# A change to a kernel

A Trainium2 kernel in raw Bass. Each change is traced through the code before it is run; then its result is given, and at the end why.

## The inputs

From the reference program:

~~~python
D_MODEL = 1024
BATCH = 1
SEQ = 256
DEPTH = 1
PLE_DIM = 256
D_POOL = 512
POOL_WINDOWS = (2, 4, 8, 16)
N_POOL_GROUPS = len(POOL_WINDOWS)
POOL_GROUP = D_POOL // N_POOL_GROUPS
D_ATTN = D_MODEL - D_POOL
N_HEADS = 8
HEAD_DIM = D_ATTN // N_HEADS
MOBA_BLOCK = 256
MOBA_TOPK = 3
Q_CHUNK = 32
NUM_BUCKETS = 32
MAX_DISTANCE = 128
D_FF = 2816
CONV_WIDTH = 3
EPS = 1e-6
D_IN = D_POOL + 3 * D_ATTN
DEPTH_2 = 2
CONV_WIDTH_2 = 512
CONV_K = 3
SWA_HEADS = 8
SWA_KV_HEADS = 2
SWA_HEAD_DIM = 64
WINDOW = 128
SWA_BLOCK = 128
GLA_HEADS = 4
GLA_DK = 64
GLA_DV = 128
GLA_GATE_RANK = 16
GLA_GATE_TAU = 16.0
GLA_CHUNK = 64
MLA_HEADS = 4
MLA_Q_RANK = 256
MLA_KV_RANK = 128
MLA_NOPE = 64
MLA_ROPE = 32
MLA_V = 128
MLA_BLOCK = 128
ROPE_THETA = 10000.0
D_FF_2 = ((-(-8 * D_MODEL // 3) + 255) // 256) * 256
ALPHA = (2.0 * DEPTH_2) ** 0.25
BETA = (8.0 * DEPTH_2) ** -0.25
LN_EPS = 1e-5
RMS_EPS = 1e-6
N_EVEN = (DEPTH_2 + 1) // 2
N_ODD = DEPTH_2 // 2
EVEN_IN = sum(EVEN_SPLITS)
def setup_inputs(seed=0):
    out = dict(first_inputs(seed))
    for name, value in second_inputs(seed + 1).items():
        if name != "x":
            out[name + "_2"] = value
    return out
def setup_inputs(seed=0):
    import zlib
    import numpy as np
    out = dict(_drawn_inputs(seed))
    spreads = {}
    factors = {'conv_b': 3.52,
     'ev_sinks_2': 8.0,
     'od_gla_w_gate_2': 3.902,
     'od_gla_b_gate_2': 8.0,
     'od_gla_norm_g_2': 8.0,
     'od_mla_q_norm_g_2': 8.0,
     'od_mla_kv_norm_g_2': 8.0}
    for name, (base, spread) in spreads.items():
        noise = np.random.default_rng([zlib.crc32(name.encode()), seed]).standard_normal(out[name].shape)
        drawn = base * np.exp(spread * noise) if base else spread * noise
        out[name] = __import__('jax').numpy.asarray(drawn.astype(out[name].dtype))
    for name, factor in factors.items():
        out[name] = (out[name] * factor).astype(out[name].dtype)
    return out
~~~

## The kernel

This version passes the check below. Parts that the changes do not touch are left out, as marked.

~~~python
from contextlib import ExitStack
import math
import numpy as np
import concourse.bass as bass
from concourse import mybir
F32 = mybir.dt.float32
F32R = mybir.dt.float32r
U8 = mybir.dt.uint8
ALU = mybir.AluOpType
ACT = mybir.ActivationFunctionType
AX_X = mybir.AxisListType.X
P = 128
SEQ = 256
D = 1024
NCH = D // P
PLE = 256
HEADS, DH = 8, 64
D_FF = 2816
NFF = D_FF // P
ALPHA = 4.0 ** 0.25
RMS_EPS, LN_EPS = 1e-6, 1e-5
BUCKETS, MAX_DISTANCE = 32, 128
GLA_H, GLA_CHUNK, GLA_TAU = 4, 64, 16.0
MLA_H, MLA_QK = 4, 96
NEG, LOWEST = -1e30, -3e38
UNIT = 1024
SLOTS = 6
# ... lines 28 to 58 left out
class Cursor:
    def __init__(self):
        self.n, self.turn, self.per = 0, None, 0
    def at(self, more=0):
        n = self.n + more
        return n if self.turn is None else self.turn * self.per + n
    def enter(self, turn, per):
        self.turn, self.per, self.start = turn, per, self.n
# ... lines 67 to 69 left out
class Chain:
    def __init__(self, eng, sem):
        self.eng, self.sem, self.count = eng, sem, Cursor()
    def done(self, ins):
        self.count.n += 1
        return ins.then_inc(self.sem, 1)
    def settle(self):
        self.eng.wait_ge(self.sem, self.count.at())
def build(nc, d, out):
    with ExitStack() as ctx:
        def sb(name, shape, dt=F32):
            return ctx.enter_context(nc.sbuf_tensor(name, shape, dt))
# ... lines 82 to 84 left out
        w_hi = sb("w_hi", [P, SLOTS, UNIT], F32R)
        w_lo = sb("w_lo", [P, SLOTS, UNIT], F32R)
        x_wide = sb("x", [P, NCH + NCH * SEQ])
        first_gain, x = x_wide[:, 0:NCH], x_wide[:, NCH:].rearrange("p (c t) -> p c t", c=NCH)
# ... lines 89 to 98 stand in the diff
        vtok = sb("vtok", [P, 2, 512])
        rinv = sb("rinv", [P, 512])
        tok_var = sb("tok_var", [P, 8])
# ... lines 102 to 108 left out
        bias = sb("bias", [P, HEADS, 384])
# ... lines 110 to 119 left out
        alpha_gain = sb("alpha_gain", [P, 8])
        alpha_shift = sb("alpha_shift", [P, 8])
# ... lines 122 to 142 left out
        h_fp, gate, conv, gate_n = (proj[:, i:i + 2, :] for i in (0, 2, 4, 6))
# ... lines 144 to 154 left out
        gained = sq[:, :, :].rearrange("p a b -> p (a b)").rearrange("p (t n) -> p t n", t=2)
        result = y[:, :, :].rearrange("p a b -> p (a b)").rearrange("p (t n) -> p t n", t=2)
        wide = bias[:, :, :].rearrange("p a b -> p (a b)")
# ... lines 158 to 164 left out
        names = """vec_loaded consts_loaded late_loaded pool_const table_ready table_copied table_stored bias_loaded
            pair_scored pair_read pair_shift pair_exp pair_scaled pair_turned pair_copied pair_summed v_turned
            head_loaded head_hi head_lo split_hi_done split_done units_done sq_ready sq_summed mean_done
            stat_done var_ready tok_rinv_ready spread_done x_chunk x_ready norm_hi operand_ready z_ready centred evac
            row_sq_ready row_var_ready last_loaded row_root_ready rows_dve rows_act rows_turned
            pooled pool_mixed mix_ready conv_done gate_act h_ready scaled
# ... lines 171 to 177 stand in the diff
        EV_IN, EV_EVEN, EV_ODD = 0, 14, 14 + 19
        x_loaded = [sem(f"x_loaded_{i}") for i in range(4)]
        STATISTICS = (2, 2, 2, 2, 4, 8, 2)
        x_mean_sb = x_sum[:, 1, :]
        def bank(b, a=0, n=512):
            return ps[:, b, a:a + n]
        def chunk(b, c):
            return ps[:, b, c * SEQ:c * SEQ + SEQ]
        def acc(c):
            return chunk(c // 2, c % 2)
        def pair(t, i):
# ... lines 189 to 194 stand in the diff
            return chunk(c // 2, c % 2) if c < 4 else chunk(2 + c % 4, 0)
        def odd_bank(c):
            return 4 + c if c < 2 else c % 4
        def bank2(b):
            return ps[:, b, :].rearrange("p (c t) -> p c t", c=2)
        def vcol(name, c, n=1):
            at = VEC[name] + c
            return vec[:, at:at + n]
        def fp(ap):
            return ap.bitcast(F32)
        def over(ap, n):
            return ap.unsqueeze(1).to_broadcast([ap.shape[0], n, ap.shape[1]])
# ... lines 207 to 217 left out
        def _(sp):
            sp.dma_start(x_wide[:, 0:NCH + 2 * SEQ], d["x_first"]).then_inc(x_loaded[0], 16)
            sp.dma_start(raw[:, 0, 0:512], d["stream"][0][:, 0:512]).then_inc(S["head_loaded"], 16)
            sp.dma_start(raw[:, 0, 512:], d["stream"][0][:, 512:]).then_inc(raw_loaded[0], 16)
            for i in range(1, 4):
                sp.dma_start(pair(x, i), d["x"][i - 1]).then_inc(x_loaded[i], 16)
# ... lines 224 to 230 left out
            with sp.Fori(1, rounds) as r:
                at = [sp.snap(r * SLOTS + s) for s in range(SLOTS)]
# ... lines 233 to 248 left out
        def _(pool):
            own = Chain(pool, S["x_own"])
            def chained(ins):
                own.done(ins)
                own.settle()
# ... lines 254 to 280 left out
            def chunk_passed(j):
                if j is not None:
                    pool.wait_ge(S["h_ready"], j)
            def sum_x(j=None):
                chunk_passed(j)
                chained(pool.tensor_tensor(x_sum[:], pair(x, 0), pair(x, 1), ALU.add))
                chained(pool.tensor_tensor(x_sum[:], x_sum[:], pair(x, 2), ALU.add))
                chunk_passed(j and j + 1)
                chained(pool.tensor_tensor(x_sum[:], x_sum[:], pair(x, 3), ALU.add))
                chained(pool.tensor_tensor(x_sum[:, 0, :], x_sum[:, 0, :], x_sum[:, 1, :], ALU.add))
                chained(pool.tensor_copy(sum_hi, x_sum[:, 0, :]))
                pool.tensor_tensor(sum_lo, x_sum[:, 0, :], fp(sum_hi), ALU.subtract).then_inc(S["x_summed"], 1)
            def centre_x(n):
                pool.wait_ge(S["x_mean_copied"], n)
# ... lines 295 to 310 stand in the diff
            norms = [0]
            row_roots(0)
            inverse_root(1)
            row_roots(1)
            pool.wait_ge(S["operand_ready"], 16)
# ... lines 316 to 322 stand in the diff
            norms[0] += 1
            inverse_root(4)
            pool.wait_ge(S["vop_lo"], 4)
            centre_x(3)
# ... lines 327 to 334 stand in the diff
        def _(pe):
            unit, sq_count, hidden, head_count = Cursor(), Cursor(), Cursor(), Cursor()
            def take():
                pe.wait_ge(S["split_done"], unit.at(1))
                return unit.n % SLOTS
            def given(last):
                last.then_inc(S["units_done"], 1)
                unit.n += 1
            def three(o, wh, wl, xh, xl, start, stop, **kw):
                pe.matmul(o, wh, xh, start=start, stop=False, **kw)
                pe.matmul(o, wh, xl, start=False, stop=False, **kw)
                return pe.matmul(o, wl, xh, start=False, stop=stop, **kw)
            def head_unit(i):
                def product(w, operand, c, k, start=False):
                    at = (2 * c + k) * P
# ... lines 350 to 373 left out
            def first_chunks(o, p, operand, hi=op_hi, lo=op_lo):
                outs = ((o, unit.n % SLOTS), (p, (unit.n + 1) % SLOTS))
                pe.wait_ge(S["split_done"], unit.at(2))
# ... lines 377 to 447 left out
            def row_part(ahead, xh, xl, t, last=False):
                pe.wait_ge(S["split_done"], unit.at(ahead + 1))
# ... lines 450 to 457 left out
                if last and t:
                    m.then_inc(S["units_done"], 2)
# ... lines 460 to 484 left out
            def mean_of_x(o):
                x_means[0] += 1
                x_sums[0] += 1
                pe.wait_ge(S["x_summed"], x_sums[0])
                pe.wait_ge(S["mean_rounded"], 1)
                pe.matmul(o, mean_r[:], sum_hi, start=True, stop=False)
                pe.matmul(o, mean_r[:], sum_lo, start=False, stop=True).then_inc(S["x_mean"], 1)
            x_means, x_sums = [0], [0]
            def mean_from_row(o):
                x_means[0] += 1
                pe.matmul(o, w_gate[:, 256:384], proj[0:33, 2, :], start=True, stop=True).then_inc(S["x_mean"], 1)
# ... lines 496 to 503 left out
            def square_mean(b, chunks=2):
                def src(c):
# ... lines 506 to 508 left out
                    return sq[:, c, :]
                token_means(b, [(0, 0, [lambda c=c: src(c) for c in (0, 1, 4)[:chunks]])])
            sums = [0]
            def spread(places):
                spreads[0] += 1
                pe.wait_ge(S["tok_rinv_ready"], spreads[0])
                for i, (col, b, at) in enumerate(places):
                    m = pe.transpose(bank(b, at, P), tok_rinv[:, col:col + 1].to_broadcast([P, P]), ident[:])
                m.then_inc(S["spread_done"], 1)
            spreads = [0]
            def add_residual():
                for c in range(NCH):
                    if c % 2 == 0:
                        pe.wait_ge(S["x_centred"], 12 + c // 2 + 1)
# ... lines 523 to 533 stand in the diff
                j, start, stat = hidden.n, 4 if shifted else 2, 0 if shifted else 4
                first_chunks(bank(start, 0, n), bank(start + 1, 0, n), operand, hi, lo)
                pe.wait_ge(S[free[0]], free[1])
                ahead = 1 if shifted else 0
                out_chunk(bank(6, 0, n), hi, lo, ks=range(ahead))
                square_mean(stat, 2 if shifted else 3)
                out_chunk(bank(6, 0, n), hi, lo, ks=range(ahead, ahead + 4))
                spread([(0, stat, SEQ), (1, stat, SEQ + P)])
                out_chunk(bank(6, 0, n), hi, lo, ks=range(ahead + 4, NCH))
                if not shifted:
                    pe.wait_ge(S["ple_evac"], 2)
                out_chunk(bank(7, 0, n), hi, lo)
                pe.wait_ge(S["rinv_copied"], scaled)
                down(0, j + 1, first=True)
# ... lines 548 to 570 stand in the diff
                    add_residual()
                    pe.wait_ge(S["h_ready"], j + NFF)
                    row_part(1, h_hi[:, 1, :], h_lo[:, 1, :], 0, last=True)
                    row_part(0, h_hi[:, 0, :], h_lo[:, 0, :], 1)
                    row_part(1, h_hi[:, 1, :], h_lo[:, 1, :], 1, last=True)
                else:
                    down(0, j + NFF - 1)
                    down(1, j + NFF, last=True)
                hidden.n += NFF
# ... lines 580 to 703 left out
            pe.wait_ge(S["x_mean_copied"], 1)
# ... lines 705 to 731 left out
            def span_pair(i):
# ... lines 733 to 737 left out
                for a in range(2):
                    for t in range(2):
                        at = 2 * i + (2 * t if i == 3 else 0)
                        both = spans[:, at:at + 2, :].rearrange("p l k -> p (l k)")
# ... lines 742 to 802 left out
            pe.wait_ge(S["vop_lo"], 4)
# ... lines 804 to 818 left out
            pe.wait_ge(S["x_mean_copied"], 3)
# ... lines 820 to 891 left out
            pe.wait_ge(S["x_mean_copied"], 3)
# ... lines 893 to 895 left out
        def _(act):
            own = Chain(act, S["act_step"])
            unit, split, head_count, hidden = (Cursor() for _ in range(4))
            def split_hi(between=None):
                s, turn = split.n % SLOTS, split.n // SLOTS
                act.wait_ge(raw_loaded[s], 16 * turn + 16 if split.turn is None else split.turn * 16 + (16 * turn + 16))
                if split.turn is not None or split.n >= SLOTS:
                    act.wait_ge(S["units_done"], split.at(1 - SLOTS))
# ... lines 904 to 914 left out
            def split_hi_by_half():
                act.wait_ge(S["head_loaded"], 16)
                act.activation(w_hi[:, 0, 0:512], raw[:, 0, 0:512], ACT.Copy).then_inc(S["head_hi"], 1)
                act.wait_ge(raw_loaded[0], 16)
                act.activation(w_hi[:, 0, 512:], raw[:, 0, 512:], ACT.Copy).then_inc(S["split_hi_done"], 1)
                split.n += 1
            def step(ahead=True, between=None):
                if ahead:
                    split_hi(between)
                unit.n += 1
            def unit_done():
                act.wait_ge(S["units_done"], unit.at())
# ... lines 927 to 933 left out
            def squares(i, src):
                act.activation(pair(sq, i), src, ACT.Square).then_inc(S["sq_ready"], 1)
# ... lines 936 to 944 left out
            def operand_piece(dst, src, ready, i):
                act.wait_ge(S[ready], seen[ready] + i + 1)
                act.activation(pair(dst, i), pair(src, i), ACT.Copy).then_inc(S["norm_hi"], 2)
            def operand_hi(src, gain=None):
                for c in range(NCH):
                    if gain is None:
                        act.wait_ge(S["x_chunk"], NCH + c + 1)
# ... lines 952 to 960 left out
            def normed_operand(gain, shift, layer):
                accs[0] += 3
                act.wait_ge(S["units_done"], unit.at(-2))
                act.activation(op_hi_wide[:, :, SEQ:], vcol(shift, layer * 8, 8).unsqueeze(2).to_broadcast([P, NCH, 2]),
                               ACT.Copy).then_inc(S["shift_hi"], 1)
# ... lines 966 to 974 left out
            def copy_mean(n, b=6):
                act.wait_ge(S["x_mean"], n)
                act.activation(x_mean_sb, chunk(b, 0), ACT.Copy).then_inc(S["x_mean_copied"], 1)
            def copy_out(dst, src, func=ACT.Copy, scale=1.0):
                act.activation(dst, src, func, scale=scale).then_inc(S["evac"], 1)
            def pair_exp(g, sink):
# ... lines 981 to 984 left out
                for b, cols in enumerate((slice(0, P), slice(P, 384))):
                    for e in range(2):
                        i = 2 * b + e
                        m = act.activation(pair_logit[:, r, e, cols], pair_logit[:, r, e, cols], ACT.Exp,
                                           bias=pair_stat[:, r, i:i + 1], accum_out=pair_stat[:, r, 4 + i:5 + i])
# ... lines 990 to 995 left out
            def pair_attention(g, values_ready, sink=False):
# ... lines 997 to 1010 left out
                    pair_copy(g + 2)
                step()
                step()
# ... lines 1014 to 1058 stand in the diff
                act.wait_ge(x_loaded[i], 16)
                for c in (2 * i, 2 * i + 1):
                    act.activation(op_hi[:, c, :], x[:, c, :], ACT.Copy, scale=first_gain[:, c:c + 1]
                                   ).then_inc(S["norm_hi"], 1)
# ... lines 1063 to 1066 left out
            for i in range(4):
                squares(i, pair(x, i))
            for c in range(16):
# ... lines 1070 to 1073 left out
                if c == 12:
# ... lines 1075 to 1077 left out
                    act.activation(p_hi[:], pt[:], ACT.Copy).then_inc(S["p_hi_done"], 1)
                    act.activation(mean_r[:], mean_w[:, 0, :], ACT.Copy).then_inc(S["mean_rounded"], 1)
            v_units = unit.n
            def moba_values_ready():
                act.wait_ge(S["units_done"], v_units)
# ... lines 1083 to 1100 left out
            for c in range(NCH):
                step()
                unit_done()
                act.activation(sq[:, c, :], chunk(gate_bank(c), 0), ACT.Sigmoid).then_inc(S["sig_done"], 1)
# ... lines 1105 to 1108 left out
            for c in range(18):
                step()
                unit_done()
                copy_out(proj[:, c, :] if c < 16 else (swa_k, swa_v)[c - 16], chunk(c % 4, 0),
                         scale=DH ** -0.5 if 12 <= c < 16 else 1.0)
                if c == 9:
                    copy_mean(1)
            def swa_values_ready():
                act.wait_ge(S["v_turned"], 1)
# ... lines 1118 to 1124 stand in the diff
                if i > 2:
                    act.wait_ge(S["faded"], i - 2)
                at = (i + 1) % 2 * P
                src = ps[:, 6:8, :].rearrange("p a (t k) -> p a t k", t=2)[:, :, :, at:at + P]
                act.activation(gee[:, i % 2, :].rearrange("p (a t k) -> p a t k", a=2, t=2), src, ACT.Exp,
                               scale=1.0 / GLA_TAU).then_inc(S["fade"], 1)
            def normed_x(i):
                act.wait_ge(S["x_scaled"], i + 1)
                for k in (2 * i, 2 * i + 1):
                    act.activation(x[:, k, :], sq[:, k, :], ACT.Identity, bias=vcol("ln_ffn_b", k),
                                   scale=vcol("ln_ffn_g", k)).then_inc(S["x_normed"], 1)
            def load_exp():
                act.activation(first[:], minus_half[:, 0:1], ACT.Exp)
            for c in range(10):
# ... lines 1139 to 1141 left out
                if c == 3:
# ... lines 1143 to 1147 left out
                    act.activation(soft, soft, ACT.Ln, bias=1.0).then_inc(S["softplus_done"], 1)
# ... lines 1149 to 1162 left out
                if c == 7:
                    for i in range(4):
                        act.wait_ge(S["x_normed"], 8 + 2 * i + 2)
                        act.activation(pair(mix_hi, i), pair(x, i), ACT.Copy).then_inc(S["vop_hi"], 1)
                if c == 8:
                    act.wait_ge(S["evac"], EV_ODD + 8)
                    own.done(act.activation(sq[:, 4:6, :], proj[:, 0:2, :], ACT.Square))
                    act.activation(sq[:, 6, :], proj[:, 3, :], ACT.Square).then_inc(S["mla_sq"], 1)
# ... lines 1171 to 1185 left out
            for b in range(2):
                m = act.activation(mq[0:64, 2 * b:2 * b + 2, :], ps[0:64, b, :].rearrange("p (c t) -> p c t", c=2), ACT.Copy,
                                   scale=MLA_QK ** -0.5)
# ... lines 1189 to 1194 left out
            for a in range(2):
                act.activation(pair(sq, a), bank2(2 + a), ACT.Square).then_inc(S["gla_sq"], 1)
# ... lines 1197 to 1199 left out
            for i in range(2):
                step()
                unit_done()
                act.activation(proj[:, 10 + i, :], chunk(7 - i, 0), ACT.Silu).then_inc(S["gr_done"], 1)
# ... lines 1204 to 1218 left out
            act.wait_ge(S["pair_summed"], 9)
            act.activation(mix_hi[:, 4:6, :], ps[:, 4:6, 0:SEQ], ACT.Copy).then_inc(S["mla_mix_hi"], 1)
            pair_copy(9)
# ... lines 1222 to 1228 stand in the diff
                               accum_out=row_sq[:, b:b + 1]).then_inc(S["row_sq_ready"], 1)
            assert unit.n == UNITS and split.n == UNITS, (unit.n, split.n)
        @block.vector
        def _(dve):
            own = Chain(dve, S["dve_step"])
            unit, split, stats, hidden, head_count, ln = (Cursor() for _ in range(6))
            hi_n, means = [0], [0]
            def split_lo():
                s = split.n % SLOTS
                dve.wait_ge(S["split_hi_done"], split.at(1))
                if centred(split.n):
                    m = dve.scalar_tensor_tensor(w_lo[:, s, :], raw[:, s, :], row_mean[:, s:s + 1], fp(w_hi[:, s, :]),
                                                 ALU.add, ALU.subtract)
                else:
                    m = dve.tensor_tensor(w_lo[:, s, :], raw[:, s, :], fp(w_hi[:, s, :]), ALU.subtract)
                m.then_inc(S["split_done"], 1)
                split.n += 1
            def split_lo_left():
                s = split.n % SLOTS
                dve.wait_ge(S["split_hi_done"], split.at(1))
# ... lines 1249 to 1262 left out
            def step(ahead=True):
                if ahead:
                    split_lo()
                unit.n += 1
            def unit_done():
                dve.wait_ge(S["units_done"], unit.at())
            def chained(ins):
                own.done(ins)
                own.settle()
# ... lines 1272 to 1292 left out
            def hand_statistic(b, eps):
# ... lines 1294 to 1298 left out
                dve.tensor_scalar(tok_var[:, 0:n], bank(b, 0, n), eps, None, ALU.add).then_inc(S["var_ready"], 1)
# ... lines 1300 to 1308 left out
            def post_norm(n, gain, eps, operand=None):
                def variance(t):
                    dve.wait_ge(S["row_sq_ready"], 4 * n + 2 * t + 2)
                    dve.tensor_scalar(row_var[:, t:t + 1], row_sq[:, 2 * t:2 * t + 1], row_sq[:, 2 * t + 1:2 * t + 2],
                                      eps(t), ALU.add, ALU.add).then_inc(S["row_var_ready"], 1)
# ... lines 1314 to 1344 left out
            def last_layer_norm(n):
                def piece(v, t, f):
                    return v[:, t, f * 512:f * 512 + 512]
                def variance(t):
                    dve.wait_ge(S["row_sq_ready"], 4 * n + 2 * t + 2)
                    dve.tensor_scalar(row_var[:, t:t + 1], row_sq[:, 2 * t:2 * t + 1], row_sq[:, 2 * t + 1:2 * t + 2],
                                      LN_EPS, ALU.add, ALU.add).then_inc(S["row_var_ready"], 1)
                def gain(t, f):
# ... lines 1353 to 1373 left out
            def layer_norm(gain, shift, layer, between=None):
                k = ln.n
                ln.n += 1
                dve.wait_ge(S["shift_hi"], k + 1)
# ... lines 1378 to 1382 left out
                dve.wait_ge(S["x_centred"], 4 * k + 4)
# ... lines 1384 to 1394 left out
            def put_mix(c, n, src, to_hi=mix_hi, to_lo=mix_lo):
                hi, lo = to_hi[:, c:c + n, :], to_lo[:, c:c + n, :]
                chained(dve.tensor_copy(hi, src))
                dve.tensor_tensor(lo, src, fp(hi), ALU.subtract).then_inc(S["mix_ready"], n)
            def sinks_of(g):
                at = VEC["sinks"] + g % 4
# ... lines 1401 to 1439 left out
            def pair_mix(g, turned):
# ... lines 1441 to 1445 left out
                dve.tensor_tensor(lo, src, fp(hi), ALU.subtract).then_inc(S["mix_ready"], 1)
# ... lines 1447 to 1470 left out
            def copy_rinv(b):
                rinvs[0] += 1
                dve.wait_ge(S["spread_done"], stats.n)
                dve.tensor_copy(rinv[:, 0:SEQ], chunk(b, 1)).then_inc(S["rinv_copied"], 1)
                dve.wait_ge(S["rinv_copied"], rinvs[0])
            rinvs = [0]
# ... lines 1477 to 1488 stand in the diff
                        eps = RMS_EPS if convolve else LN_EPS
                        hand_statistic(4 if convolve else 0, eps)
                        dve.wait_ge(S["tok_rinv_ready"], stats.n)
                        step()
                        copy_rinv(4 if convolve else 0)
                    for part in range(2):
                        if begins:
                            if part:
# ... lines 1497 to 1503 stand in the diff
                                chained(dve.tensor_tensor(g, chunk(up, 0), rinv[:, 0:SEQ], ALU.mult))
                                chained(dve.tensor_scalar(conv[:, c, :], g, wcol(2 * NFF, j), wcol(3 * NFF, j),
                                                          ALU.mult, ALU.add))
                                chained(dve.scalar_tensor_tensor(conv[:, c, 1:], g[:, 0:SEQ - 1], wcol(NFF, j),
                                                                 conv[:, c, 1:], ALU.mult, ALU.add))
                                dve.scalar_tensor_tensor(conv[:, c, 2:], g[:, 0:SEQ - 2], wcol(0, j), conv[:, c, 2:],
                                                         ALU.mult, ALU.add).then_inc(S["conv_done"], 1)
                            else:
                                own.done(dve.tensor_tensor(g, chunk(up, 0), rinv[:, 0:SEQ], ALU.mult))
                                dve.tensor_copy(shift_col[:, c:c + 1], bank(4 + 2 * c, SEQ, 1)
                                                ).then_inc(S["conv_done"], 1)
                    unit_done()
# ... lines 1516 to 1521 stand in the diff
                        chained(dve.scalar_tensor_tensor(h_fp[:, c, :], conv[:, c, :], bank(5 + 2 * c, SEQ, 1),
                                                         gate[:, c, :], ALU.add, ALU.mult))
                    chained(dve.tensor_copy(h_hi[:, c, :], h_fp[:, c, :]))
                    dve.tensor_tensor(h_lo[:, c, :], h_fp[:, c, :], fp(h_hi[:, c, :]), ALU.subtract
                                      ).then_inc(S["h_ready"], 1)
                    if begins:
                        split_lo()
                        if convolve:
# ... lines 1530 to 1556 stand in the diff
            for i in range(4):
                if i == 0:
                    split_lo_by_half()
# ... lines 1560 to 1563 left out
                for c in (2 * i, 2 * i + 1):
                    m = dve.scalar_tensor_tensor(op_lo[:, c, :], x[:, c, :], first_gain[:, c:c + 1], fp(op_hi[:, c, :]),
                                                 ALU.mult, ALU.subtract)
# ... lines 1567 to 1577 left out
            for c in range(16):
# ... lines 1579 to 1618 left out
                if c == 14:
                    dve.wait_ge(S["pool_mixed"], 1)
                    for g in range(4):
                        src = chunk(g // 2, g % 2)
                        chained(dve.tensor_scalar(mix_hi[:, g, :], src, vcol("pool_scale", g), None, ALU.mult))
                        dve.scalar_tensor_tensor(mix_lo[:, g, :], src, vcol("pool_scale", g), fp(mix_hi[:, g, :]),
                                                 ALU.mult, ALU.subtract).then_inc(S["mix_ready"], 1)
# ... lines 1626 to 1704 left out
            def scaled_x(i):
                dve.tensor_tensor(pair(sq, i), pair(y, i), over(rinv[:, 0:SEQ], 2), ALU.mult).then_inc(S["x_scaled"], 1)
            for c in range(10):
# ... lines 1708 to 1728 left out
                if c == 4:
                    dve.wait_ge(S["softplus_done"], 1)
                    dve.scalar_tensor_tensor(log_gate, bank(7), 0.0, soft, ALU.min, ALU.subtract).then_inc(S["gate_summed"], 1)
                    scaled_x(2)
                    dve.wait_ge(S["gate_hi"], 1)
                    dve.tensor_tensor(log_lo, log_gate, fp(log_hi), ALU.subtract).then_inc(S["gate_split"], 1)
# ... lines 1735 to 1741 left out
                if c == 7:
                    for i in range(4):
                        dve.wait_ge(S["vop_hi"], i + 1)
                        dve.tensor_tensor(pair(mix_lo, i), pair(x, i), fp(pair(mix_hi, i)), ALU.subtract
                                          ).then_inc(S["vop_lo"], 1)
# ... lines 1747 to 1758 left out
            dve.tensor_copy(rinv[:], bank(0)).then_inc(S["rinv_ready"], 1)
# ... lines 1760 to 1776 left out
            turned, scale = sq[lo_q, 4:8, :], MLA_QK ** -0.5
# ... lines 1778 to 1786 left out
            dve.tensor_tensor(mq[lo_q, :, :], mq[lo_q, :, :], turned, ALU.add).then_inc(S["rope_done"], 1)
# ... lines 1788 to 1813 left out
            dve.tensor_tensor(mix_lo[:, 4:6, :], ps[:, 4:6, 0:SEQ], fp(mix_hi[:, 4:6, :]), ALU.subtract
# ... lines 1815 to 1818 left out
            dve.wait_ge(S["pair_summed"], 10)
            put_mix(6, 2, ps[:, 4:6, 0:SEQ])
            step()
# ... lines 1822 to 1828 stand in the diff
    k, n = w.shape
    t = w.reshape(k // P, P, n // P, P)
    if per_chunk == "out":
# ... lines 1832 to 1835 left out
def token_units(w):
    k, n = w.shape
    per = UNIT // n
    return w.reshape(k // P // per, per, P, n).transpose(0, 2, 1, 3).reshape(-1, P, UNIT)
def feed_forward_units(w_gate, w_up, w_down):
    g, u, dn = units_of(w_gate, "out"), units_of(w_up, "out"), units_of(w_down, "in")
    order = [g[0], u[0], g[1], u[1]]
    for j in range(2, NFF):
        order += [dn[j - 2], g[j], u[j]]
    return np.stack(order + [dn[NFF - 2], dn[NFF - 1]])
def stream_of(i):
# ... lines 1847 to 1861 left out
    mean = np.full((D, 1), 1.0 / D, np.float32)
# ... lines 1863 to 1919 left out
def arrays_of(i):
# ... lines 1921 to 1931 left out
    gate = np.concatenate([i["od_gla_w_gate_2"][0], np.zeros((16, 256), np.float32), i["od_gla_b_gate_2"]], 0)
# ... lines 1933 to 1948 left out
~~~

## The check

Each version is built for the chip and then run in the instruction-level simulator with its race detector on. The run must end, and the outputs must be finite and agree with the reference within bounds. A version can fail by a data race, a semaphore race, a deadlock, NaN or inf, wrong values, a read of memory that it has not written, or a refusal by the build. The simulator fills memory that was never written with NaN and refuses most reads of bytes that still belong to an earlier tile.

## Change 1, to the kernel above

~~~diff
--- before.py
+++ after.py
@@ -89,10 +89,10 @@
         op_hi_wide = sb("op_hi", [P, NCH, SEQ + 2], F32R)
         op_lo_wide = sb("op_lo", [P, NCH, SEQ + 2], F32R)
         op_hi, op_lo = op_hi_wide[:, :, 0:SEQ], op_lo_wide[:, :, 0:SEQ]
-        mix_hi = sb("mix_hi", [P, NCH, SEQ], F32R)
-        mix_lo = sb("mix_lo", [P, NCH, SEQ], F32R)
-        p_hi = sb("p_hi", [P, 2, SEQ], F32R)
-        p_lo = sb("p_lo", [P, 2, SEQ], F32R)
+        mix = sb("mix", [P, 2, NCH, SEQ], F32R)
+        mix_hi, mix_lo = mix[:, 0], mix[:, 1]
+        p_both = sb("p_both", [P, 2, 2, SEQ], F32R)
+        p_hi, p_lo = p_both[:, 0], p_both[:, 1]
         y = sb("y", [P, NCH, SEQ])
         sq = sb("sq", [P, NCH, SEQ])
         proj = sb("proj", [P, 16, SEQ])
@@ -171,7 +171,7 @@
             mean_rounded p_hi_done p_split ple_done ple_evac sig_done gate_z softplus_done gate_summed gate_hi gate_split spans_rounded span_done fade faded faded_cleared
             level_done level_kept v_copied gla_out gla_sq gla_copied gla_normed gr_done
             mla_sq mla_normed rinv_ready mla_hi mla_split rope_done mla_evac mla_mix_hi
-            shift_hi x_own x_scaled x_normed x_summed x_mean x_mean_copied x_centred vop_hi vop_lo
+            shift_hi x_own x_scaled x_normed to_norm normed_hi normed_lo half_copied alpha_made x_summed x_mean x_mean_copied x_centred vop_hi vop_lo
             act_step dve_step result_ready acc_done rinv_copied out_stored""".split()
         S = {n: sem(n) for n in names}
         raw_loaded = [sem(f"raw_loaded_{s}") for s in range(SLOTS)]
@@ -189,6 +189,9 @@
             return t[:, 2 * i:2 * i + 2, :]
         def turned_apart(c):
             return chunk(4 + c // 2, c % 2) if c < 6 else chunk(1, c % 2)
+        def normed(c, n=1):
+            both = mix[:, :, 2 + c:2 + c + n, :] if c < 6 else p_both[:, :, c - 6:c - 6 + n, :]
+            return both if n > 1 else both[:, :, 0, :]
         def gate_bank(c):
             return (4, 5, 2, 3, 0, 1, 2, 3)[c]
         def in_out(c):
@@ -295,16 +298,7 @@
                 for i in range(4):
                     pool.tensor_tensor(pair(x, i), pair(x, i), over(x_mean_sb, 2), ALU.subtract
                                        ).then_inc(S["x_centred"], 1)
-            def normed_x(gain, shift, scaled, j):
-                pool.wait_ge(S["rinv_copied"], scaled)
-                for i in range(4):
-                    chunk_passed(j + 2 + i)
-                    own.done(pool.tensor_tensor(pair(sq, i), pair(y, i), over(rinv[:, 0:SEQ], 2), ALU.mult))
-                own.settle()
-                for c in range(NCH):
-                    chunk_passed(j + 6 + c)
-                    pool.tensor_scalar(x[:, c, :], sq[:, c, :], gain[:, c:c + 1], shift[:, c:c + 1], ALU.mult, ALU.add
-                                       ).then_inc(S["x_normed"], 1)
+            def sum_normed_x(j):
                 norms[0] += 1
                 pool.wait_ge(S["x_normed"], 8 * norms[0])
                 sum_x(j + 14)
@@ -316,7 +310,7 @@
             sum_x()
             centre_x(1)
             inverse_root(2)
-            normed_x(vcol("ln_mix_g", 0, 8), vcol("ln_mix_b", 0, 8), 2, NFF)
+            sum_normed_x(NFF)
             centre_x(2)
             pool.memset(faded[0], 0.0).then_inc(S["faded_cleared"], 1)
             inverse_root(3)
@@ -327,8 +321,9 @@
             inverse_root(5)
             inverse_root(6)
             own.done(pool.tensor_scalar(alpha_gain[:], vcol("ln_mix_g", 8, 8), ALPHA, None, ALU.mult))
-            chained(pool.tensor_scalar(alpha_shift[:], vcol("ln_mix_b", 8, 8), ALPHA, None, ALU.mult))
-            normed_x(alpha_gain, alpha_shift, 4, 2 * NFF)
+            own.settle()
+            pool.tensor_scalar(alpha_shift[:], vcol("ln_mix_b", 8, 8), ALPHA, None, ALU.mult).then_inc(S["alpha_made"], 1)
+            sum_normed_x(2 * NFF)
             centre_x(4)
             row_roots(2)
         @block.tensor
@@ -523,11 +518,20 @@
                     for t in range(2):
                         pe.matmul(ps[:, 2 * t + c // 4, c % 4 * P:c % 4 * P + P], x[:, c, t * P:t * P + P], ident[:],
                                   start=False, stop=False, is_transpose=True, skip_group_check=True)
+            norms = [0]
             def feed_forward(operand, free, scaled, shifted=True, final=False):
                 hi, lo, n = (op_hi_wide, op_lo_wide, SEQ + 2) if shifted else (op_hi, op_lo, SEQ)
                 def up(c):
                     out_chunk(bank(4 + 2 * c, 0, n), hi, lo)
                     out_chunk(bank(5 + 2 * c, 0, n), hi, lo)
+                def up_normed(c):
+                    for b in (4 + 2 * c, 5 + 2 * c):
+                        s = take()
+                        for k in range(NCH):
+                            w, x_both = slice(k * P, k * P + P), normed(k)
+                            m = three(bank(b, 0, SEQ), w_hi[:, s, w], w_lo[:, s, w], x_both[:, 0, :], x_both[:, 1, :],
+                                      k == 0, k == NCH - 1)
+                        given(m)
                 def down(c, j, first=False, last=False):
                     pe.wait_ge(S["h_ready"], j)
                     (in_chunk if shifted and not final else row_chunk)(h_hi[:, c, :], h_lo[:, c, :], first, last)
@@ -548,23 +552,35 @@
                 up(0)
                 down(1, j + 2)
                 up(1)
-                turns = NFF // 2 - 3
+                later = up
+                if shifted:
+                    down(0, j + 3)
+                    up(0)
+                    down(1, j + 4)
+                    up(1)
+                    norms[0] += 1
+                    later = up_normed
+                done = 2 if shifted else 0
+                turns = (NFF - done) // 2 - 3
                 with pe.Fori(0, turns) as i:
                     unit.enter(i, 6)
-                    down(0, i * 2 + (j + 3))
-                    up(0)
-                    down(1, i * 2 + (j + 4))
-                    up(1)
+                    down(0, i * 2 + (j + 3 + done))
+                    if shifted:
+                        pe.wait_ge(S["normed_hi"], NCH * norms[0])
+                        pe.wait_ge(S["normed_lo"], 4 * norms[0])
+                    later(0)
+                    down(1, i * 2 + (j + 4 + done))
+                    later(1)
                     unit.leave(turns)
                 down(0, j + NFF - 3)
-                up(0)
+                later(0)
                 if shifted:
                     pe.wait_ge(S["h_ready"], j + NFF - 2)
                     mean_of_x(chunk(6, 0))
                 down(1, j + NFF - 2)
                 if shifted:
                     pe.wait_ge(S["x_mean_copied"], x_means[0])
-                up(1)
+                later(1)
                 if final:
                     pe.wait_ge(S["h_ready"], j + NFF - 1)
                     row_part(0, h_hi[:, 0, :], h_lo[:, 0, :], 0)
@@ -1014,45 +1030,64 @@
                 pair_copy(g + 3)
                 step()
                 step()
-            def feed_forward(convolve, late=0, mean=0):
+            def normed_pair(i, gain, shift, own_gain, own_shift):
+                act.wait_ge(S["to_norm"], 4 * normed_n[0] + i + 1)
+                for c in (2 * i, 2 * i + 1):
+                    act.activation(normed(c)[:, 0, :], sq[:, c, :], ACT.Identity, bias=shift[:, c:c + 1],
+                                   scale=gain[:, c:c + 1]).then_inc(S["normed_hi"], 1)
+                    act.activation(x[:, c, :], sq[:, c, :], ACT.Identity, bias=own_shift[:, c:c + 1],
+                                   scale=own_gain[:, c:c + 1]).then_inc(S["x_normed"], 1)
+            normed_n = [0]
+            def feed_forward(convolve, late=0, mean=0, norm=None):
                 j0 = hidden.n
-                def hidden_chunk(c, j):
+                def hidden_chunk(c, j, whole=False):
                     for part in range(2):
                         step(ahead=not (late and isinstance(j, int) and j == NFF - 1))
-                    act.wait_ge(S["conv_done"], j + (j0 + 1))
+                    if whole:
+                        act.wait_ge(S["units_done"], unit.at(-1))
+                    else:
+                        act.wait_ge(S["conv_done"], j + (convs[0] + 1))
                     if convolve:
                         m = act.activation(gate[:, c, :], conv[:, c, :], ACT.Gelu_apprx_tanh)
+                    elif whole:
+                        m = act.activation(gate[:, c, :], bank(4 + 2 * c, 0, SEQ), ACT.Silu)
                     else:
                         m = act.activation(gate[:, c, :], gate_n[:, c, :], ACT.Silu, bias=shift_col[:, c:c + 1])
                     m.then_inc(S["gate_act"], 1)
+                    if norm and isinstance(j, int) and 2 <= j < 6:
+                        normed_pair(j - 2, *norm)
                 hidden_chunk(0, 0)
                 hidden_chunk(1, 1)
-                step()
-                hidden_chunk(0, 2)
-                step()
-                hidden_chunk(1, 3)
-                turns = NFF // 2 - 3
+                for j in range(2, 4 if convolve else 6):
+                    step()
+                    hidden_chunk(j % 2, j)
+                done = 0 if convolve else 2
+                turns = (NFF - done) // 2 - 3
+                if norm:
+                    normed_n[0] += 1
                 per = sum(centred(split.n + i) for i in range(6))
                 with act.Fori(0, turns) as i:
                     unit.enter(i, 6)
                     split.enter(i, 6)
                     own.count.enter(i, per)
                     step()
-                    hidden_chunk(0, i * 2 + 4)
+                    hidden_chunk(0, i * 2 + (4 + done), whole=not convolve)
                     step()
-                    hidden_chunk(1, i * 2 + 5)
+                    hidden_chunk(1, i * 2 + (5 + done), whole=not convolve)
                     unit.leave(turns)
                     split.leave(turns)
                     own.count.leave(turns)
                 step()
-                hidden_chunk(0, NFF - 2)
+                hidden_chunk(0, NFF - 2, whole=not convolve)
                 if mean:
                     copy_mean(mean)
                 step()
-                hidden_chunk(1, NFF - 1)
+                hidden_chunk(1, NFF - 1, whole=not convolve)
                 step(ahead=not late)
                 step(ahead=not late)
                 hidden.n = j0 + NFF
+                convs[0] += NFF if convolve else 6
+            convs = [0]
             act.wait_ge(S["pool_const"], 1)
             own.done(act.activation(first[:], mean_w[:, 0, 0:1], ACT.Copy))
             for i in range(4):
@@ -1118,7 +1153,8 @@
                 copy_out(vtok[:, :, 0:P], bank(6, 0, SEQ).rearrange("p (t n) -> p t n", t=2))
             pair_attention(4, swa_values_ready, sink=True)
             normed_operand("ln_mix_g", "ln_mix_b", 0)
-            feed_forward(False, mean=2)
+            layer_gain, layer_shift = vcol("ln_mix_g", 0, 8), vcol("ln_mix_b", 0, 8)
+            feed_forward(False, mean=2, norm=(layer_gain, layer_shift, layer_gain, layer_shift))
             normed_operand("ln_ffn_g", "ln_ffn_b", 0)
             def fade(i):
                 act.wait_ge(S["span_done"], (i + 1) // 2)
@@ -1222,7 +1258,9 @@
             for _ in range(5):
                 step()
             normed_operand("ln_mix_g", "ln_mix_b", 1)
-            feed_forward(False, late=2, mean=4)
+            act.wait_ge(S["alpha_made"], 1)
+            feed_forward(False, late=2, mean=4,
+                         norm=(vcol("ln_mix_g", 8, 8), vcol("ln_mix_b", 8, 8), alpha_gain, alpha_shift))
             for b in range(4):
                 acc_complete(b)
                 act.activation(wide[:, b * 512:b * 512 + 512], bank(b), ACT.Square, scale=D ** -0.5,
@@ -1477,12 +1515,25 @@
             def split_p():
                 dve.wait_ge(S["p_hi_done"], 1)
                 dve.tensor_tensor(p_lo[:], pt[:], fp(p_hi[:]), ALU.subtract).then_inc(S["p_split"], 1)
-            def feed_forward(convolve, late=0, deferred=False):
+            def scaled_pair(i):
+                dve.tensor_tensor(pair(sq, i), pair(y, i), over(rinv[:, 0:SEQ], 2), ALU.mult).then_inc(S["to_norm"], 1)
+            def normed_lo_pair(i, scaled_by):
+                dve.wait_ge(S["x_normed"], (NCH * 2 if scaled_by else 0) + 2 * i + 2)
+                dve.wait_ge(S["normed_hi"], NCH * normed_n[0] + 2 * i + 2)
+                both = normed(2 * i, 2)
+                if scaled_by:
+                    m = dve.scalar_tensor_tensor(both[:, 1], pair(x, i), 1.0 / scaled_by, fp(both[:, 0]),
+                                                 ALU.mult, ALU.subtract)
+                else:
+                    m = dve.tensor_tensor(both[:, 1], pair(x, i), fp(both[:, 0]), ALU.subtract)
+                m.then_inc(S["normed_lo"], 1)
+            normed_n = [0]
+            def feed_forward(convolve, late=0, deferred=False, scaled_by=None):
                 j0 = hidden.n
                 def wcol(at, j):
                     return vec[:, bass.ds(j + (VEC["conv_w"] + at), 1)] if not isinstance(j, int) else \
                         vec[:, j + VEC["conv_w"] + at:j + VEC["conv_w"] + at + 1]
-                def hidden_chunk(c, j):
+                def hidden_chunk(c, j, whole=False):
                     begins = isinstance(j, int) and j == 0
                     up = 2 if begins and convolve else 4 + 2 * c
                     if begins:
@@ -1497,7 +1548,7 @@
                                 step(ahead=False)
                         else:
                             step(ahead=not (late and isinstance(j, int) and j == NFF - 1))
-                        if part == 0:
+                        if part == 0 and not whole:
                             unit_done()
                             g = gate_n[:, c, :]
                             if convolve:
@@ -1516,6 +1567,9 @@
                     if convolve:
                         dve.wait_ge(S["gate_act"], j + (j0 + 1))
                         chained(dve.tensor_tensor(h_fp[:, c, :], gate[:, c, :], chunk(up + 1, 0), ALU.mult))
+                    elif whole:
+                        dve.wait_ge(S["gate_act"], j + (j0 + 1))
+                        chained(dve.tensor_tensor(h_fp[:, c, :], gate[:, c, :], chunk(up + 1, 0), ALU.mult))
                     else:
                         chained(dve.tensor_tensor(conv[:, c, :], chunk(up + 1, 0), rinv[:, 0:SEQ], ALU.mult))
                         dve.wait_ge(S["gate_act"], j + (j0 + 1))
@@ -1530,27 +1584,33 @@
                             dve.wait_ge(S["var_ready"], stats.n)
                             own.done(dve.tensor_scalar(tok_ffn[:], tok_var[:, 0:2], eps, None, ALU.mult))
                 hidden_chunk(0, 0)
-                hidden_chunk(1, 1)
-                step()
-                hidden_chunk(0, 2)
-                step()
-                hidden_chunk(1, 3)
-                turns, per = NFF // 2 - 3, 8 + 2 * convolve
+                for j in range(1, 4 if convolve else 6):
+                    if j > 1:
+                        step()
+                    hidden_chunk(j % 2, j)
+                    if not convolve and j < 5:
+                        scaled_pair(j - 1)
+                    if not convolve and j > 1:
+                        normed_lo_pair(j - 2, scaled_by)
+                done = 0 if convolve else 2
+                if not convolve:
+                    normed_n[0] += 1
+                turns, per = (NFF - done) // 2 - 3, 10 if convolve else 4
                 with dve.Fori(0, turns) as i:
                     unit.enter(i, 6)
                     split.enter(i, 6)
                     own.count.enter(i, per)
                     step()
-                    hidden_chunk(0, i * 2 + 4)
+                    hidden_chunk(0, i * 2 + (4 + done), whole=not convolve)
                     step()
-                    hidden_chunk(1, i * 2 + 5)
+                    hidden_chunk(1, i * 2 + (5 + done), whole=not convolve)
                     unit.leave(turns)
                     split.leave(turns)
                     own.count.leave(turns)
                 step()
-                hidden_chunk(0, NFF - 2)
-                step()
-                hidden_chunk(1, NFF - 1)
+                hidden_chunk(0, NFF - 2, whole=not convolve)
+                step()
+                hidden_chunk(1, NFF - 1, whole=not convolve)
                 step(ahead=not late and not deferred)
                 step(ahead=not late and not deferred)
                 hidden.n = j0 + NFF
@@ -1822,7 +1882,7 @@
             step()
             step()
             layer_norm("ln_mix_g", "ln_mix_b", 1)
-            feed_forward(False, late=2)
+            feed_forward(False, late=2, scaled_by=ALPHA)
             last_layer_norm(2)
             assert unit.n == UNITS and split.n == UNITS, (unit.n, split.n)
 def units_of(w, per_chunk):
~~~

### Trace

1. The hunks in order.
- Buffers: `mix_hi/mix_lo` and `p_hi/p_lo` become halves of `mix` and `p_both`, with the same total bytes. `normed(c)` is `mix[:, :, 2+c]` for c<6 and `p_both[:, :, c-6]` for c=6,7.
- Semaphores: `to_norm normed_hi normed_lo half_copied alpha_made` are added.
- Pool: `normed_x` loses its writes to `sq` and `x` and only sums; `alpha_shift` now signals `alpha_made`.
- PE: two more `down`/`up` pairs before the loop, `up_normed` after it, 7 turns for 8, and waits on `normed_hi`/`normed_lo`.
- ScalarE: `normed_pair`, a `whole` path reading PSUM directly, and a `convs` count.
- VectorE: `scaled_pair`, `normed_lo_pair`, the `whole` path, own count 4 per turn.

2. Shapes. `normed(k)` with n=1 gives [128,2,256], so `x_both[:, 0, :]` is [128,256] in F32R. `normed(6, 2)` gives `p_both[:, :, 0:2]`, and `both[:, 1]` is [128,2,256], matching `pair(x, 3)`. ScalarE and VectorE write these through F32R views, as they did for `op_hi`/`op_lo`. The matmul output is 256 fp32 columns in one bank, inside the 2 KiB limit. `start` is on k==0 only, and the group ends before another opens there. Legal.

3. Chunk counts, NFF=22. For `shifted`, chunks 0..5 precede the loop, 7 turns of 2 give 6..19, and the tail does 20 and 21. PE loop waits on `h_ready` are j+5+2i and j+6+2i; the last turn has j+17 and j+18, followed by j+19. For the convolving pass `done` is 0: 8 turns, waits j+3 .. j+18. ScalarE does 6+14+2 or 4+16+2, and VectorE the same. The loop starts 6 units later, so slot phase is unchanged with SLOTS=6. The stream order dn, g, u is kept.

4. Does `own.count.enter(i, 4)` match VectorE's body? A whole chunk does `chained` on `h_fp` and `chained` on `h_hi`: 2, so 4 per turn. The old nonconvolving value 8 came from g, conv, h_fp, h_hi, which shows `split_lo` adds none. Matches. Convolving has 5 per chunk, 10 per turn.

5. `conv_done`. VectorE signals it only with `not whole`: 22, then 6, then 6. ScalarE waits j+`convs[0]`+1: 1..22, 23..28, 29..34. `gate_act` still rises every chunk and VectorE waits j+j0+1. Exact.

6. Is `units_done >= unit.at(-1)` enough for ScalarE to read bank 4+2c? Both steps of the chunk have advanced `unit.n`, so minus one covers the gate unit. `up_normed` writes bank 4+2c first and gives that unit, then bank 5+2c. ScalarE reading bank 4 beside PE writing bank 5 is a different bank. VectorE reads `chunk(up + 1, 0)` after the unconditional `unit_done()`, so the up unit has ended.

7. Reuse of these banks and of `gate`. PE writes bank 4+2c for chunk j+2 only after `down` waited for chunk j's `h_ready`. That came after VectorE read `gate` and bank 5+2c, and `gate_act` came after ScalarE read bank 4+2c. ScalarE rewrites `gate` only after that later unit. VectorE rewrites `h_hi` after its own `unit_done`, which includes the preceding down unit. `mean_of_x(chunk(6, 0))` still follows `h_ready` j+20, meaning chunk 19 is done with banks 6 and 7, and `later(1)` waits for the copy.

8. Pair hand-off in the first shifted pass. VectorE after chunk 1 does `scaled_pair(0)` (`to_norm` 1); after chunk 2, `scaled_pair(1)` and `normed_lo_pair(0)`; after chunk 4, `scaled_pair(3)` (`to_norm` 4); after chunk 5, `normed_lo_pair(3)`. ScalarE at chunk 2 waits `to_norm` 1 and raises `normed_hi` and `x_normed` to 2; at chunk 5 both reach 8. The low pair 0 wants 2 and 2, pair 3 wants 8 and 8. In the last pass `to_norm` goes 5..8, `normed_hi` 10..16, and `x_normed` starts at 16: 8 here plus 8 from ScalarE's odd-layer `normed_x`. The base `NCH * 2` fits. Pool's third count wants 24.

9. Can PE block before the chunks that feed `normed_lo`? At turn 0 it runs `down(0, j+5)`, then waits for `4 * norms[0]`. Chunk 5's units are already given, so ScalarE can finish `normed_pair(3)` and VectorE `normed_lo_pair(3)` without another PE unit. The skipped `step` calls of `late` show splitting is 4 units ahead. Splitting unit u+4 needs `units_done` at u-1, which is met. No cycle.

10. A second possible cycle: ScalarE waits `alpha_made` before the last pass, while Pool reaches the alphas only after `inverse_root(6)`. STATISTICS has entries 0..6, so number 6 is this pass's own statistic. PE reaches `square_mean` through `first_chunks` (2 units) and part of one more. Four units of the pass were split before ScalarE stops, and `normed_operand` ran before the stop. VectorE's `hand_statistic` precedes its `step()`. Pool then finishes the root, the alphas follow, and ScalarE goes on. Some inner lines of `square_mean` and `inverse_root` are left out, but nothing printed asks ScalarE for more. The alphas are safe: `own.settle()` covers `alpha_gain`, and the signal is on `alpha_shift`.

11. Removed Pool waits: `rinv_copied` and several `chunk_passed`. `scaled_pair` runs after `dve.wait_ge(S["rinv_copied"], ...)` inside `copy_rinv`. Its `sq` writes follow `spread_done`, hence the statistic matmuls that read `sq`. The next `sq` writes by VectorE come after `x_normed` 8, so ScalarE has read them. Pool's `centre_x` rewrites `x` while VectorE once read it: it waits for `x_mean_copied`, whose matmul waited for `h_ready` j+20, long after low pair 3.

12. VectorE waited `x_centred`, and ScalarE waits for VectorE's `to_norm`. Old contents of `mix` and `p_both`: the mixing output projection is consumed before y exists, and the p product comes before the first shifted pass. The next writer of `mix_hi` waits on later units. Whether a hidden name lives in `mix` chunks 2..7 or p cannot be seen; the offset 2 leaves chunks 0 and 1 alone.

13. Values. Old: W(gain·y)·rinv plus W·shift; new: W(gain·y·rinv + shift). Equal. With `scaled_by=ALPHA`, x is ALPHA times the normed value, and the low part is x/ALPHA minus hi, off by fp32 rounding only. The old form used `bank(..., SEQ, 1)` for the shift; the new form no longer reads that column.

14. Weighing. Counts, banks, and hand-offs close. The riskiest new access is PE's read of `normed(k)`, closed by `pe.wait_ge(S["normed_lo"], 4 * norms[0])`; the riskiest wait is `alpha_made`, closed by the four units already split. Remaining doubt is in hidden aliases. A pass is the forecast.

Verdict before the run: it passes the check (chance of passing: 85 in 100).

### Result

The version passed the check. It also gave the right result on a Trainium2 chip.

## Why change 1 passed

A near version failed with a data race:

~~~text
RaceCondition: Single-core race (core 0)
WRITE(sq) without proper synchronization with prior op READ(sq) which is Activation instruction #458, but this WRITE is only synchronized with Activation instructions through #452.
Prior Instruction I-5723 : ACT Activation wait:S[x_scaled]>=1 out=[dt.float32@x_set+8:[[2056, 128], [1, 256]]] in=[dt.float32@sq_set:[[2048, 128], [1, 256]], dt.float32@vec_set+176:[[204, 128], [1, 1]], dt.float32@vec_set+160:[[204, 128], [1, 1]], 0] func=ActivationFunctionType.Identity  update:S[x_normed]++1
[cut]
~~~

From that version to this one:

~~~diff
--- before.py
+++ after.py
@@ -172,5 +172,5 @@
             level_done level_kept v_copied gla_out gla_sq gla_copied gla_normed gr_done
             mla_sq mla_normed rinv_ready mla_hi mla_split rope_done mla_evac mla_mix_hi
-            shift_hi x_own x_scaled x_normed normed_hi normed_lo alpha_made x_summed x_mean x_mean_copied x_centred vop_hi vop_lo
+            shift_hi x_own x_scaled x_normed to_norm normed_hi normed_lo half_copied alpha_made x_summed x_mean x_mean_copied x_centred vop_hi vop_lo
             act_step dve_step result_ready acc_done rinv_copied out_stored""".split()
         S = {n: sem(n) for n in names}
@@ -1032,5 +1032,5 @@
                 step()
             def normed_pair(i, gain, shift, own_gain, own_shift):
-                act.wait_ge(S["x_scaled"], 4 * normed_n[0] + i + 1)
+                act.wait_ge(S["to_norm"], 4 * normed_n[0] + i + 1)
                 for c in (2 * i, 2 * i + 1):
                     act.activation(normed(c)[:, 0, :], sq[:, c, :], ACT.Identity, bias=shift[:, c:c + 1],
@@ -1517,5 +1517,5 @@
                 dve.tensor_tensor(p_lo[:], pt[:], fp(p_hi[:]), ALU.subtract).then_inc(S["p_split"], 1)
             def scaled_pair(i):
-                dve.tensor_tensor(pair(sq, i), pair(y, i), over(rinv[:, 0:SEQ], 2), ALU.mult).then_inc(S["x_scaled"], 1)
+                dve.tensor_tensor(pair(sq, i), pair(y, i), over(rinv[:, 0:SEQ], 2), ALU.mult).then_inc(S["to_norm"], 1)
             def normed_lo_pair(i, scaled_by):
                 dve.wait_ge(S["x_normed"], (NCH * 2 if scaled_by else 0) + 2 * i + 2)
~~~

The easiest thing to break is the hand-off of `sq` from VectorE to ScalarE, because two producers use the same buffer. `scaled_pair` fills it in each shifted feed-forward pass, and `scaled_x` fills it for the norm between the layers. In this version `scaled_pair` ends in `.then_inc(S["to_norm"], 1)`, and `normed_pair` waits for `4 * normed_n[0] + i + 1`, which is 1 to 4 and then 5 to 8. `x_scaled` therefore counts only `scaled_x`, and `act.wait_ge(S["x_scaled"], i + 1)` in `normed_x` cannot pass early.

The near version raised `x_scaled` in both places. The first shifted pass left it at 4, so all four waits of `normed_x` were already met. The message's prior op waits `S[x_scaled]>=1`, reads `sq`, writes `x` and raises `x_normed`. This is `normed_x(0)`: in `normed_pair` the wait precedes the write to `normed(c)`, not the one to `x`. The unordered WRITE(sq) is likely the multiply in `scaled_x(0)`; the cut message does not name it.

The rule comes from the code: a fixed threshold orders a reader only if no earlier producer has already supplied that count. The message shows the race that follows.

The trace in hindsight. The forecast was right. Step 8 decides it: `to_norm` runs 1 to 4 and 5 to 8, `normed_hi` ends at 8 and 16, and `x_normed` starts the last pass at 16, all of which recount. Step 1 misplaces `up_normed`: read literally, it puts it after the PE loop, while `later(0)` and `later(1)` call it inside the loop as well as in the tail; nothing else rests on that phrase. Step 8 has a gap: it counts `to_norm` but never says why `normed_x`, which waits on `x_scaled` for only `i + 1`, cannot share that counter with `scaled_pair` at that threshold, and that is the near version's fault. Step 11 covers the `sq` reads of `normed_pair`, not those of `normed_x`. Steps 10 and 12 rested partly on left-out lines: the inner statistic code, and the other uses of `mix` and `p_both`. The pass in the simulator and the right result on the chip settle both doubts for this program.

To carry over. When a change adds a second producer phase for a buffer, check every wait with a fixed threshold on the semaphore it raises: increments from the earlier phase can satisfy a later phase's wait before its data is written.
